# A change to a kernel

A Trainium2 kernel in raw Bass. Each change is traced through the code before it is run; then its result is given, and at the end why.

## The inputs

From the reference program:

~~~python
D_MODEL = 1024
BATCH = 1
SEQ = 256
DEPTH = 1
CHUNK = 64
Q_BLOCK = 128
RWKV_WIDTH = D_MODEL // 2
RWKV_HEAD = 64
RWKV_HEADS = RWKV_WIDTH // RWKV_HEAD
DECAY_LORA = 64
AAA_LORA = 64
GATE_LORA = 128
DIFF_WIDTH = D_MODEL - RWKV_WIDTH
DIFF_HEAD = 64
DIFF_HEADS = DIFF_WIDTH // (2 * DIFF_HEAD)
MEM_LEN = 256
XATTN_HEADS = 4
XATTN_HEAD = D_MODEL // XATTN_HEADS
N_EXPERTS = 32
TOP_K = 4
D_FF = D_MODEL
SWIGLU_LIMIT = 7.0
SWIGLU_ALPHA = 1.702
MOE_BLOCK = 256
NORM_EPS = 1e-5
GN_EPS = 64e-5
RWKV_COL_SIZES = (RWKV_WIDTH, RWKV_WIDTH, RWKV_WIDTH, DECAY_LORA, AAA_LORA, GATE_LORA)
SHIFT_COLS = sum(RWKV_COL_SIZES)
IN_COLS = SHIFT_COLS + 3 * DIFF_WIDTH
kernel_name = "hybrid_rwkv7_diffattn_moe_block"
_drawn_inputs = setup_inputs
def setup_inputs(seed: int = 0) -> dict:
    key = jax.random.key(seed)
    ks = iter(jax.random.split(key, 40))
    L, D, E, F = DEPTH, D_MODEL, N_EXPERTS, D_FF
    nrm = lambda shape, s: jax.random.normal(next(ks), shape, jnp.float32) * s
    ratio = jnp.linspace(0.0, 1.0, RWKV_WIDTH, dtype=jnp.float32)
    return {
        "x": nrm((BATCH, SEQ, D), 1.0),
        "mem": nrm((BATCH, MEM_LEN, D), 1.0),
        "norm1_g": 1.0 + nrm((L, D), 0.02),
        "w_in": nrm((L, D, IN_COLS), D ** -0.5),
        "mu_shift": jax.random.uniform(next(ks), (L, SHIFT_COLS), jnp.float32),
        "w0": (-6.5 + 5.0 * ratio ** 0.9)[None, :] + nrm((L, RWKV_WIDTH), 0.1),
        "w2": nrm((L, DECAY_LORA, RWKV_WIDTH), 0.1 * DECAY_LORA ** -0.5),
        "a0": nrm((L, RWKV_WIDTH), 0.1),
        "a2": nrm((L, AAA_LORA, RWKV_WIDTH), AAA_LORA ** -0.5),
        "g2": nrm((L, GATE_LORA, RWKV_WIDTH), GATE_LORA ** -0.5),
        "k_k": 0.85 + nrm((L, RWKV_WIDTH), 0.02),
        "k_a": 1.0 + nrm((L, RWKV_WIDTH), 0.02),
        "r_k": nrm((L, RWKV_HEADS, RWKV_HEAD), 0.1),
        "lnx_g": 1.0 + nrm((L, RWKV_WIDTH), 0.02),
        "lnx_b": nrm((L, RWKV_WIDTH), 0.02),
        "lam_q1": nrm((L, DIFF_HEAD), 0.1),
        "lam_k1": nrm((L, DIFF_HEAD), 0.1),
        "lam_q2": nrm((L, DIFF_HEAD), 0.1),
        "lam_k2": nrm((L, DIFF_HEAD), 0.1),
        "subln_g": 1.0 + nrm((L, 2 * DIFF_HEAD), 0.02),
        "w_out": nrm((L, D, D), D ** -0.5),
        "norm2_g": 1.0 + nrm((L, D), 0.02),
        "mem_norm_g": 1.0 + nrm((L, D), 0.02),
        "wq_x": nrm((L, D, D), D ** -0.5),
        "wkv_x": nrm((L, D, 2 * D), D ** -0.5),
        "wo_x": nrm((L, D, D), D ** -0.5),
        "norm3_g": 1.0 + nrm((L, D), 0.02),
        "router_w": nrm((L, D, E), D ** -0.5),
        "router_b": nrm((L, E), 0.01),
        "moe_w1": nrm((L, E, D, 2 * F), D ** -0.5),
        "moe_b1": nrm((L, E, 2 * F), 0.01),
        "moe_w2": nrm((L, E, F, D), F ** -0.5),
        "moe_b2": nrm((L, E, D), 0.01),
        "final_g": 1.0 + nrm((D,), 0.02),
    }
def setup_inputs(seed=0):
    import zlib
    import numpy as np
    out = dict(_drawn_inputs(seed))
    spreads = {}
    factors = {'w2': 4.234,
     'k_k': 4.781,
     'k_a': 2.906,
     'lnx_g': 2.67,
     'norm2_g': 5.141,
     'mem_norm_g': 4.244,
     'moe_b1': 38.543,
     'moe_b2': 44.625,
     'final_g': 8.089,
     'norm3_g': 3.971,
     'router_b': 8.0}
    for name, (base, spread) in spreads.items():
        noise = np.random.default_rng([zlib.crc32(name.encode()), seed]).standard_normal(out[name].shape)
        drawn = base * np.exp(spread * noise) if base else spread * noise
        out[name] = __import__('jax').numpy.asarray(drawn.astype(out[name].dtype))
    for name, factor in factors.items():
        out[name] = (out[name] * factor).astype(out[name].dtype)
    return out
~~~

## The kernel

This version passes the check below. Parts that the changes do not touch are left out, as marked.

~~~python
import itertools
from contextlib import ExitStack
import concourse.bass as bass
from concourse import mybir
F32 = mybir.dt.float32
BF16 = mybir.dt.bfloat16
I32 = mybir.dt.int32
U32 = mybir.dt.uint32
ALU = mybir.AluOpType
ACT = mybir.ActivationFunctionType
AX = mybir.AxisListType
P = 128
T = 256
# ... lines 14 to 17 left out
NH = 8
NP = NH // 2
# ... lines 20 to 64 left out
def program(nc, a, out):
    with ExitStack() as ctx:
        def sb(name, shape, dt=F32):
            return ctx.enter_context(nc.sbuf_tensor(name, shape, dt))
        sems = {}
        def sem(name):
            if name not in sems:
                sems[name] = ctx.enter_context(nc.semaphore(name))
            return sems[name]
        ring = sb("ring", [P, RING, SLOT])
        NF = 25088
        arena = sb("arena", [P, NF])
# ... lines 77 to 119 left out
        Zr = cut(E0, NT, NH, 2 * HD)
        Vn, Bn, Kn = (cut(E0 + 2048 + 1024 * n, NT, RW) for n in range(3))
        Zf = cut(E0 + 5120, NT, NH, 2 * HD)
        LGMH = side(4, NT, NH, 4 * CH)
        XTb = side(8, NT, NH, CH)
        Z1 = side(9, NT, NH, P)
        Lsb = side(9, NT, NH, CH)
        Z2 = cut(BK0, NT, NH, P)
        PhiPsi = side(8, NCH, NP, 2 * HD)
        kmT = side(10, KC, T)
        memT = side(3, KC, T)
        memN = side(4, NT, D)
        vm = side(11, NT, D)
        soft = [side(5, 2, 512)] + [side(11, 2, 2, 512)[:, n] for n in range(2)]
        St = cut(BK0, NCH, NP, HD)
        RhT = cut(BT0, NP, T)
        Y0 = cut(KT0, NT, RW)
        Yn = cut(P0 + 1024, NT, RW)
        lamv = cut(GT0 + 256, 4, HD)
        lora = cut(QD0 + 2048, RW)
        g2s = cut(QD0 + 2560, RW)
        atT = [cut(P0 + 2048 + 512 * n, 512) for n in range(2)]
        L16, X16, w16 = (cut(E0 + 5120 + 256 * n, SUB, SUB) for n in range(3))
        rk = cut(E0 + 6144, NP, T)
        krs, kra, krb = (cut(KT0 + 256 * n, T) for n in range(3))
        odn = cut(XT0, NT, RW)
        dsq = cut(P0 + 3072, 512)
        osq, ysq = cut(XT0 + 1024, P), side(11, HD)
        squares, squares2 = cut(P0, D), cut(P0 + D, D)
        sd = cut(P0 + 3072, NP, HD)
        bv = rT
        qx = cut(E0, KC, T)
        x2T = cut(E0 + 2048, KC, T)
        oT = cut(E0 + 2048, KC, T)
        px = [cut(P0 + 1024 * n, 2, 2, T) for n in range(XH // 2)]
        pxT = [cut(AR0 + 1024 * n, NT, 2, T) for n in range(XH // 2)]
        x3T = cut(P0, KC, T)
        squares3, squares4 = cut(E0 + 2 * SLOT, 3 * WCOL), cut(P0 + SLOT, WCOL)
        R0 = E0 + 6144
        lg = cut(R0, NT, E)
        rt = cut(R0 + 64, 64)
        rest = cut(R0 + 128, NT, E)
        ge = cut(R0 + 192, NT, E)
        mask = cut(R0 + 256, NT, E)
        gate = cut(R0 + 320, NT, E)
        queue = cut(R0 + 384, NT, E)
        onehot = cut(R0 + 960, BLK)
        b1a = cut(R0 + 448, 512)
        M0 = P0
        xe, xeT, gg, sg, ll, yy = (cut(M0 + 512 * n, 512) for n in range(6))
        ac, acT = sg, gg
        sel = cut(M0 + 3072, NT, BLK)
        selg = cut(M0 + 3200, NT, P)
        iota1, lim = cut(M0 + 3456, BLK), cut(M0 + 3520, 2)
        flat = lambda v: v.rearrange("p a b -> p (a b)")
        gg2, sg2, acT2 = (side(5, 3 * 512)[:, 512 * n:512 * (n + 1)] for n in range(3))
        ac2 = sg2
        units = [flat(ring[:, 4 * u:4 * u + 4, :]) for u in range(3)] + [cut(XT0, UNIT), cut(BT0, UNIT)]
        y = units[2][:, 0:NT * D].rearrange("p (i d) -> p i d", i=NT)
        ident = sb("ident", [P, P])
        extra = sb("extra", [P, SLOT])
        masks = extra[:, 0:512].rearrange("p (a b) -> p a b", a=4)
        onesbd, keep = extra[:, 512:640], extra[:, 640:896]
        hselT = extra[0:NH, 896:1408].rearrange("p (a b) -> p a b", a=NP)
        hsel = extra[:, 1408:1440].rearrange("p (a b) -> p a b", a=NP)
        dst_ = extra[:, 1440:1504]
        diagonal = extra[:, 1568:1696].rearrange("p (a b) -> p a b", a=4)
        tail, dec = (extra[:, 1504 + 32 * n:1536 + 32 * n].rearrange("p (a b) -> p a b", a=NP) for n in range(2))
        post = sb("post", [P, NT, PASSES + 1, E])
        iota = sb("iota", [P, P])
        iotaE = sb("iotaE", [P, E])
        tri = sb("tri", [P, P])
        ones = sb("ones", [P, P])
        identE = sb("identE", [P, E + 1])
        prm = sb("prm", [P, NROWS])
        rws = sb("rws", [P, KC, E])
        GT = rws[:, :, :].rearrange("p a b -> p (a b)")
        spare = (extra, cut(AR0, SLOT))
        fing = cut(AR0, D)
        def piece(k, m):
            p = k % (2 * SLOTS + 1)
            if p == 2 * SLOTS:
                return spare[m][:, :]
            at = (2 * (p % 2) + m) * SLOT
            return units[p // 2][:, at:at + SLOT]
        def slot_of(n):
            return n if n < SLOTS else (n - 1) % SLOTS
        rbs = sb("rbs", [P, E])
# ... lines 208 to 213 stand in the diff
        ix8 = sb("ix8", [P, NT, 8], U32)
        npass = sb("npass", [1, 1], I32)
        blocks = nc.dram_tensor("blocks", (2, P // SUB, NT * NH, SUB, SUB), F32, kind="Internal").ap()
        filled = [sem(f"bank{b}_filled") for b in range(8)]
        drained = [sem(f"bank{b}_drained") for b in range(8)]
        where, count = {}, [0] * 8
        def place(name, bank):
            assert name not in where
            count[bank] += 1
            where[name] = (bank, count[bank])
        def chunk(label, bank=None):
            place(label, ORDER.index(label) % 2 if bank is None else bank)
        place("x_factors", 2)
        chunk("in2")
        chunk("in3")
        place("mem_factors", 3)
        chunk("in6", 4)
        chunk("in0")
        place("ksum", 6)
        chunk("in1")
        for n in range(2):
            place(f"lw{n}", 2 + n)
            place(f"la{n}", 4 + n)
            place(f"lg{n}", 6 + n)
        chunk("in4")
        for n in range(2):
            place(f"kb{n}", 2 + n)
        for n in (5, 7, 8, 9, 10):
            chunk(f"in{n}")
        for q in range(2):
            place(f"L{q}", 6 + q)
        for q in range(4):
            place(f"nat0{q}", 2 + q)
        for i in range(NT):
            for q in range(2):
                place(f"LGMH{i}{q}", (6, 4)[i] + q)
        for q in range(4):
            place(f"nat1{q}", 2 + q)
        for n in range(2):
            place(f"bo{n}", 4 + n)
        UNITS = [(0, (0, 1, 2, 3)), (1, (0, 1)), (1, (2, 3))]
        place("sc00", 2)
        place("sc01", 3)
        chunk("in11")
        for i in range(NT):
            place(f"MV{i}", 6 + i)
        for nm in ("z1", "z2"):
            for g in range(4):
                place(f"{nm}{g}", 2 + g)
        chunk("in12")
        for g in range(4):
            place(f"z3{g}", 2 + g)
        chunk("kv0")
        for c in range(4):
            place(f"Rh{c}", 2 + c)
        for i in range(NT):
            place(f"yz{i}", 6 + i)
        for u in (1, 2):
            place(f"sc{u}0", 0)
            place(f"sc{u}1", 1)
        for u in range(3):
            place(f"at{u}", 2)
            place(f"od{u}", 3)
        for c in range(NCH - 1):
            place(f"PP{c}", (4, 5, 6, 7)[c % 4])
        for i in range(NT):
            place(f"Y{i}0", 0)
            place(f"Y{i}1", 1)
            for c in range(4 * i, min(4 * i + 4, NCH - 1)):
                if c:
                    place(f"S{c}", 6 + c % 2)
        chunk("kv1", 4)
        chunk("kv2", 5)
        for i in range(NT):
            place(f"odT{i}", 2 + i)
        chunk("kv3")
        chunk("kv4")
        chunk("kv5")
        for i in range(NT):
            place(f"ynT{i}", 2 + i)
# ... lines 294 to 332 left out
        def product(eng, name):
            b, k = where[name]
            eng.wait_ge(filled[b], k)
            return ps[:, b, :]
# ... lines 337 to 351 left out
        def gbc(name, n0, n):
            r = ROW[name] + n0
            return prm[:, r:r + n].unsqueeze(2).to_broadcast([P, n, P])
        block = ctx.enter_context(nc.Block())
        @block.sync
        def _(sp):
# ... lines 358 to 482 left out
                        else:
                            load(n)
                    for half in range(2):
                        if half:
                            released_again(0)
                        for m in range(2):
                            quarter(SLOTS, half, m)
                    for n in range(SLOTS + 1, FIRST):
                        released_again((2 * n + 1 - 11) // 2)
                        for half in range(2):
                            if n == FIRST - 1 and half:
                                for m in range(2):
                                    quarter(n, half, m)
                            else:
                                half_unit(n, half)
                    for n in range(FIRST, UNITS_ALL - PAIR):
                        released_again(n - SLOTS)
                        load(n)
                    for n in load_last():
                        released_again(n - SLOTS)
            sp.dma_start(fing[:, :], a["final_g"].unsqueeze(0).to_broadcast([P, D])).then_inc(sem("fing_in"), 16)
            for c in range(2):
                sp.wait_ge(sem("y0_ready"), c + 1)
                sp.dma_start(out[0, 0:P, c * 512:(c + 1) * 512], y[:, 0, c * 512:(c + 1) * 512]).then_inc(sem("out_written"), 16)
            sp.wait_ge(sem("out_written"), 32)
            sp.wait_ge(sem("out1_written"), 32)
        @block.gpsimd
        def _(pool):
            g = nc.gpsimd
            n = [0]
            def link(ins):
                n[0] += 1
                ins.then_inc(sem("pool_step"), 1)
                pool.wait_ge(sem("pool_step"), n[0])
            link(g.memset(ident[:, :], 0.0))
            link(g.affine_select(out=ident[:, :], in_=ident[:, :], compare_op=ALU.not_equal, fill=1.0, base=0,
                                 pattern=[[-1, P]], channel_multiplier=1))
            pool.sem_inc(sem("ident_ready"), 1)
            g.memset(ones[:, :], 1.0).then_inc(sem("ones_ready"), 1)
            link(g.memset(onesbd[:, :], 1.0))
            link(g.affine_select(out=onesbd[:, 0:HD], in_=onesbd[:, 0:HD], compare_op=ALU.is_ge, fill=0.0, base=HD - 1,
                                 pattern=[[0, HD]], channel_multiplier=-1))
            link(g.affine_select(out=onesbd[:, HD:P], in_=onesbd[:, HD:P], compare_op=ALU.is_ge, fill=0.0, base=-HD,
                                 pattern=[[0, HD]], channel_multiplier=1))
            link(g.memset(keep[:, :], 1.0))
            link(g.memset(keep[:, 0:T:CH], 0.0))
            link(g.memset(masks[:, :, :], 1.0))
            for m in range(4):
                v = masks[:, m, :].rearrange("p (c t) -> p c t", t=CH)
                link(g.affine_select(out=v, in_=v, compare_op=ALU.is_ge, fill=0.0, base=0,
                                     pattern=[[-CH, P // CH], [0, CH]], channel_multiplier=1))
                link(g.affine_select(out=v, in_=v, compare_op=ALU.is_ge, fill=0.0, base=CH - 1 if m else SUB - 1,
                                     pattern=[[CH, P // CH], [0, CH]], channel_multiplier=-1))
                if m:
                    w = masks[:, m, :]
                    link(g.affine_select(out=w, in_=w, compare_op=ALU.is_ge, fill=0.0, base=-1 if m == 2 else 0,
                                         pattern=[[1, P]], channel_multiplier=-1))
                else:
                    link(g.affine_select(out=v, in_=v, compare_op=ALU.is_ge, fill=0.0, base=-SUB,
                                         pattern=[[0, P // CH], [1, CH]], channel_multiplier=0))
            for r in range(P // CH):
                link(g.tensor_copy(diagonal[r * CH:(r + 1) * CH, :, :], masks[r * CH:(r + 1) * CH, :, r * CH:(r + 1) * CH]))
            link(g.memset(tri[:, :], 1.0))
            link(g.affine_select(out=tri[:, :], in_=tri[:, :], compare_op=ALU.is_ge, fill=0.0, base=-1,
                                 pattern=[[1, P]], channel_multiplier=-1))
            link(g.iota(iota[:, :].rearrange("p (a b) -> p a b", a=2), [[0, 2], [1, BLK]], base=0, channel_multiplier=0,
                        allow_small_or_imprecise_dtypes=True))
            link(g.iota(iotaE[:, :], [[1, E]], base=0, channel_multiplier=0, allow_small_or_imprecise_dtypes=True))
            link(g.memset(hsel[:, :, :], 0.0))
            for j in range(NP):
                link(g.memset(hsel[0:HD, j, 2 * j:2 * j + 1], 1.0))
                link(g.memset(hsel[HD:P, j, 2 * j + 1:2 * j + 2], 1.0))
            link(g.memset(hselT[:, :, :], 0.0))
            hv = hselT[:, :, :].rearrange("p j (q c) -> p j q c", q=2)
            link(g.affine_select(out=hv, in_=hv, compare_op=ALU.not_equal, fill=1.0, base=0,
                                 pattern=[[-2, NP], [-1, 2], [0, HD]], channel_multiplier=1))
            link(g.memset(identE[:, :], 0.0))
            for q in range(4):
                link(g.affine_select(out=identE[:, 0:E], in_=identE[:, 0:E], compare_op=ALU.not_equal, fill=1.0, base=-q * E,
                                     pattern=[[-1, E]], channel_multiplier=1))
# ... lines 563 to 570 stand in the diff
        @block.scalar
        def _(act):
            s = nc.scalar
            n = [0]
            def link(ins):
                n[0] += 1
                ins.then_inc(sem("act_step"), 1)
                act.wait_ge(sem("act_step"), n[0])
            def sumsq(src, col):
                for i in range(NT):
                    link(s.activation(squares[:, :], src[:, i, :], ACT.Square, accum_out=st[:, col + i:col + i + 1]))
                act.sem_inc(sem("stat_ready"), 1)
            act.wait_ge(sem("ones_ready"), 1)
            link(s.activation(st[:, 63:64], ones[:, 0:1], ACT.Square))
            act.wait_ge(sem("x0_in"), 16)
            s.activation(squares[:, :], h[:, 0, :], ACT.Square, accum_out=st[:, 2:3]).then_inc(sem("x_stat_ready"), 1)
            act.wait_ge(sem("x_stat_ready"), 1)
            act.wait_ge(sem("mem_in"), 16)
            sumsq(memN, 0)
            def copy(dst, name, view=None):
                src = product(act, name)
                drain(s.activation(dst, view(src) if view else src, ACT.Copy), name)
            two = lambda v: v.rearrange("p (a b) -> p a b", a=2)
            def unshifted(m):
                if m in UNSCALED:
                    act.wait_ge(sem("products_scaled"), UNSCALED.index(m) + 1)
                src = two(product(act, f"in{m}"))
                for q in range(2):
                    j = 2 * m + q
                    s.activation(pT[:, j, :], src[:, q, :], ACT.Identity, scale=mu1[:, j:j + 1]).then_inc(sem("unshifted_ready"), 1)
            act.wait_ge(sem("mu_ready"), 1)
            for m in UNSCALED:
                unshifted(m)
            act.wait_ge(sem("shifted_ready"), 3)
            s.activation(pT[0:64, 12, :], pT[0:64, 12, :], ACT.Tanh).then_inc(sem("lora_x_ready"), 1)
            s.activation(pT[:, 13, :], pT[:, 13, :], ACT.Tanh, scale=0.5).then_inc(sem("gd_tanh_ready"), 1)
            unshifted(0)
            unshifted(1)
            for m in range(2):
                for (z, dst, b0) in (("lw", lw, 0), ("la", aa, 4)):
                    src = two(product(act, f"{z}{m}"))
                    for q in range(2):
                        j = 2 * m + q
                        ins = s.activation(dst[:, j, :], src[:, q, :], ACT.Tanh, bias=w0h[:, b0 + j:b0 + j + 1], scale=0.5)
                        if q == 0:
                            link(ins)
                    drain(ins, f"{z}{m}")
                act.wait_ge(sem("lam_sum_ready"), 1)
                copy(gT[:, 2 * m:2 * m + 2, :], f"lg{m}", two)
            unshifted(4)
            act.wait_ge(sem("cs_ready"), 1)
            s.activation(t1[:, :, :], cs[:, :, :], ACT.Exp).then_inc(sem("exp_ready"), 1)
            s.activation(dec[:, :, :], tail[:, :, :], ACT.Exp).then_inc(sem("exp_ready"), 1)
            act.wait_ge(sem("ex_ready"), 1)
            s.activation(lw[:, :, :], lw[:, :, :], ACT.Exp).then_inc(sem("exp_ready"), 1)
            unshifted(5)
            act.wait_ge(sem("t1_free"), 1)
            s.activation(t1[:, :, :], cs[:, :, :], ACT.Exp, scale=-1.0).then_inc(sem("exp_ready"), 1)
            act.wait_ge(sem("rest_ready"), 1)
            s.activation(t3[:, :, :], t3[:, :, :], ACT.Exp).then_inc(sem("exp_ready"), 1)
            copy(qd[:, 0:2, :], "in7", two)
            for q in range(2):
                copy(Lsb[:, :, q:NH:2, :], f"L{q}", lambda v: v[:, 0:T].rearrange("p (i h k) -> p i h k", i=NT, h=NP))
                taken(act, f"L{q}")
            for j in range(P // SUB):
                cols = slice(SUB * j % CH, SUB * j % CH + SUB)
                act.dma_start(blocks[0, j].rearrange("q a b -> a q b"),
                              Lsb[SUB * j:SUB * j + SUB, :, :, cols].rearrange("a i h b -> a (i h) b"))\
                   .then_inc(sem("L_blocks_out"), 16)
            def natural_rows(i):
                copy(Zr[:, i, :, 0:HD], f"nat{i}0", lambda v: v.rearrange("p (h k) -> p h k", h=NH))
                copy(Vn[:, i, :], f"nat{i}1")
            copy(qd[:, 2:4, :], "in8", two)
            act.wait_ge(sem("L_blocks_out"), 16 * (P // SUB))
            act.dma_start(L16[:, :, :], blocks[0].rearrange("j q a b -> (j q) a b")).then_inc(sem("L16_in"), 16)
            natural_rows(0)
            copy(kd[:, 0:2, :], "in9", two)
            natural_rows(1)
            act.wait_ge(sem("X16_ready"), 1)
            act.wait_ge(sem("const_ready"), 1)
# ... lines 651 to 686 left out
            for i in range(NT):
                copy(Zr[:, i, :, HD:P], f"MV{i}", lambda v: v.rearrange("p (h k) -> p h k", h=NH))
# ... lines 689 to 717 left out
            for hh in range(NH):
# ... lines 719 to 813 left out
        def _(pe):
# ... lines 815 to 858 left out
            def factors(nm, diag):
                pe.wait_ge(sem(f"{nm}_diag_ready"), 1)
                o = begin(pe, f"{nm}_factors")
                for i in range(NT):
                    ins = t.matmul(o[:, i * P:(i + 1) * P], ones[:, :], diag[:, i, :], start=True, stop=True)
# ... lines 864 to 882 left out
            o = begin(pe, "ksum")
            for j in range(NP):
                ins = t.matmul(o[0:NH, 0:T], hsel[:, j, :], t2[:, j, :], start=(j == 0), stop=(j == NP - 1))
            done(ins, "ksum")
# ... lines 887 to 905 left out
            pe.wait_ge(sem("knorm_ready"), 1)
            for m in range(2):
                o = begin(pe, f"kb{m}")
                for q in range(2):
                    ins = t.matmul(o[:, q * T:(q + 1) * T], hselT[:, 2 * m + q, :], krs[0:NH, :], start=True, stop=True)
# ... lines 911 to 985 left out
            for i in range(NT):
# ... lines 987 to 990 left out
                for hh in range(NH):
# ... lines 992 to 1026 left out
            for i in range(NT):
                o = begin(pe, f"yz{i}")
                for hh in range(NH):
# ... lines 1030 to 1038 left out
            def states(i):
                chunks = [c for c in range(4 * i, 4 * i + 4) if c < NCH - 1]
                os_ = {c: begin(pe, f"PP{c}") for c in chunks}
                for j in range(NP):
                    for step, c, q in itertools.product(range(3), chunks, range(2)):
# ... lines 1044 to 1051 left out
                        if step == 2 and hh == NH - 1:
# ... lines 1053 to 1218 left out
            t.matmul(pos[:, E:2 * E], ones[:, :], mask[:, 0, :], start=True, stop=False)
# ... lines 1220 to 1222 left out
            for b in range(4):
                t.matmul(ps[:, b, :].rearrange("p (a t) -> p a t", a=2), unit_rows[:, 0:P], unit_rows.unsqueeze(1).to_broadcast([P, 2, T]),
# ... lines 1225 to 1236 left out
            t.matmul(most[0:1, 0:E], ones[:, 0:1], mask[:, 0, :], start=True, stop=False)
            done(t.matmul(most[0:1, 0:E], ones[:, 0:1], mask[:, 1, :], start=False, stop=True), "most")
# ... lines 1239 to 1414 left out
        def _(dve):
            v = nc.vector
            n = [0]
            def link(ins):
                n[0] += 1
                ins.then_inc(sem("dve_step"), 1)
                dve.wait_ge(sem("dve_step"), n[0])
# ... lines 1422 to 1426 left out
            def rsqrt(y, x, s1, s2):
                link(v.tensor_scalar(s1, x, -0.5, None, ALU.mult))
                link(v.tensor_scalar(y.bitcast(I32), x.bitcast(I32), -0.5, 1597463007.0, ALU.mult, ALU.add))
                for _ in range(3):
                    link(v.tensor_tensor(s2, y, y, ALU.mult))
                    link(v.tensor_tensor(s2, s2, s1, ALU.mult))
                    link(v.scalar_tensor_tensor(out=y, in0=s2, scalar=1.5, in1=y, op0=ALU.add, op1=ALU.mult))
            def rstd(c0, c1, width, eps):
                x = st[:, c0:c1]
                link(v.tensor_scalar(x, x, 1.0 / width, eps, ALU.mult, ALU.add))
                rsqrt(x, x, wk[:, 0:c1 - c0], wk[:, 32:32 + c1 - c0])
            def spread(nm, c0, diag):
                rstd(c0, c0 + NT, D, EPS)
                for i in range(NT):
                    ins = v.tensor_scalar(diag[:, i, :], ident[:, :], st[:, c0 + i:c0 + i + 1], None, ALU.mult)
                ins.then_inc(sem(f"{nm}_diag_ready"), 1)
            def scale_turned(nm, dst, g, then):
                o = product(dve, f"{nm}_factors")[:, 0:T]
                for k in range(KC):
                    r = ROW[g] + k
                    ins = v.scalar_tensor_tensor(out=dst[:, k, :], in0=dst[:, k, :], scalar=prm[:, r:r + 1], in1=o,
                                                 op0=ALU.mult, op1=ALU.mult)
                    then(k, ins)
            dve.wait_ge(sem("rows_in"), 16)
            for k in range(KC):
                if k in (0, 2, 4):
                    dve.wait_ge(sem(f"xT_part{k // 2}_in"), 16)
                r = ROW["norm1_g"] + k
                v.tensor_scalar(gx[:, k, :], xT[:, k, :], prm[:, r:r + 1], None, ALU.mult).then_inc(sem("gx_ready"), 1)
            dve.wait_ge(sem("x1_in"), 16)
            v.scalar_tensor_tensor(out=squares2[:, :], in0=h[:, 1, :], scalar=1.0, in1=h[:, 1, :], op0=ALU.mult, op1=ALU.mult,
                                   accum_out=st[:, 3:4]).then_inc(sem("x1_stat_ready"), 1)
            dve.wait_ge(sem("x1_stat_ready"), 1)
            dve.wait_ge(sem("x_stat_ready"), 1)
            dve.wait_ge(sem("ident_ready"), 1)
            spread("x", 2, xdiag)
            link(v.tensor_scalar(mu1[:, :], prm[:, ROW["mu_shift"]:ROW["mu_shift"] + 14], -1.0, 1.0, ALU.mult, ALU.add))
            dve.sem_inc(sem("mu_ready"), 1)
            link(v.tensor_scalar(w0h[:, :], prm[:, ROW["w0"]:ROW["w0"] + 8], 0.5, None, ALU.mult))
            dlink(v.tensor_copy(fx[:, :], product(dve, "x_factors")[:, 0:T]), "x_factors")
            def scale_products(m):
                o = two(product(dve, f"in{m}"))
                link(v.tensor_tensor(o, o, fx[:, :].unsqueeze(1).to_broadcast([P, 2, T]), ALU.mult))
                dve.sem_inc(sem("products_scaled"), 1)
            scale_products(2)
            dve.wait_ge(sem("gx_ready"), KC)
            v.tensor_tensor(xT[:, :, :], gx[:, :, :], fx[:, :].unsqueeze(1).to_broadcast([P, KC, T]), ALU.mult)\
             .then_inc(sem("xT_ready"), 1)
            scale_products(3)
            dve.wait_ge(sem("stat_ready"), 1)
            spread("mem", 0, mdiag)
            dve.wait_ge(sem("const_ready"), 1)
            shifts = [0]
            def shift(m):
                src = two(product(dve, f"in{m}"))
                shifts[0] += 1
                dve.wait_ge(sem("unshifted_ready"), 2 * shifts[0])
                for q in range(2):
                    j = 2 * m + q
                    mu = prm[:, ROW["mu_shift"] + j:ROW["mu_shift"] + j + 1]
                    ins = v.scalar_tensor_tensor(out=pT[:, j, 1:T], in0=src[:, q, 0:T - 1], scalar=mu, in1=pT[:, j, 1:T],
                                                 op0=ALU.mult, op1=ALU.add)
                    if q == 0:
                        link(ins)
                dlink(ins, f"in{m}")
                dve.sem_inc(sem("shifted_ready"), 1)
            pr = lambda nm, j: prm[:, ROW[nm] + j:ROW[nm] + j + 1]
            shift(2)
            shift(3)
            for j in range(NP):
                ins = v.tensor_scalar(kk[:, j, :], kT[:, j, :], pr("k_k", j), None, ALU.mult)
            link(ins)
            link(v.tensor_tensor(t2[:, :, :], kk[:, :, :], kk[:, :, :], ALU.mult))
            dve.sem_inc(sem("kksq_ready"), 1)
            dve.wait_ge(sem("memT_in"), 16)
            scale_turned("mem", memT, "mem_norm_g",
                         lambda k, ins: drain(ins, "mem_factors") if k == KC - 1 else None)
            taken(dve, "mem_factors")
            dve.sem_inc(sem("memT_ready"), 1)
            scale_products(6)
            shift(6)
            dve.wait_ge(sem("gd_tanh_ready"), 1)
            link(v.tensor_scalar(pT[:, 13, :], pT[:, 13, :], 0.5, 0.5, ALU.mult, ALU.add))
            dve.sem_inc(sem("gd_ready"), 1)
            dve.wait_ge(sem("lam_in"), 16)
            for m in range(2):
                link(v.tensor_tensor(lamv[:, 2 * m, :], lamv[:, 2 * m, :], lamv[:, 2 * m + 1, :], ALU.mult))
                link(v.reduce_sum(lam[:, m:m + 1], lamv[:, 2 * m, :], AX.X))
            dve.sem_inc(sem("lam_sum_ready"), 1)
# ... lines 1516 to 1523 stand in the diff
            link(v.tensor_scalar(lw[:, :, :], lw[:, :, :], 1.0, 0.5 * NEG_EXP_HALF, ALU.add, ALU.mult))
            for j in range(NP):
                ins = v.tensor_tensor_scan(cs[:, j, :], keep[:, :], lw[:, j, :], 0.0, ALU.mult, ALU.add)
            link(ins)
            link(v.tensor_copy(tail[:, :, :], cs[:, :, CH - 1:T:CH]))
            dve.sem_inc(sem("cs_ready"), 1)
            link(v.tensor_tensor(lw[:, :, :], cs[:, :, :], lw[:, :, :], ALU.subtract))
            dve.sem_inc(sem("ex_ready"), 1)
            cs4 = cs[:, :, :].rearrange("p j (c t) -> p j c t", t=CH)
            t34 = t3[:, :, :].rearrange("p j (c t) -> p j c t", t=CH)
            for m in range(2):
                taken(dve, f"la{m}")
            link(v.tensor_scalar(aa[:, :, :], aa[:, :, :], 0.5, 0.5, ALU.mult, ALU.add))
            for m in range(2):
                o = two(product(dve, f"kb{m}"))
                kv = kk[:, 2 * m:2 * m + 2, :]
                dlink(v.tensor_tensor(kv, o, kv, ALU.mult), f"kb{m}")
            dve.wait_ge(sem("exp_ready"), 1)
            for j in range(NP):
                ins = v.tensor_tensor(AR[:, j, :, 1, :], two(rT[:, j, :]), two(t1[:, j, :]), ALU.mult)
            link(ins)
            dve.sem_inc(sem("t1_free"), 1)
            shift(4)
            product(dve, "lg1")
            for j in range(NP):
                ins = v.tensor_tensor(t34[:, j], tail[:, j, :].unsqueeze(2).to_broadcast([P, NCH, CH]), cs4[:, j], ALU.subtract)
            link(ins)
            dve.sem_inc(sem("rest_ready"), 1)
            for j in range(NP):
                link(v.tensor_scalar(KT[:, j, :], aa[:, j, :], 1.0, pr("k_a", j), ALU.subtract, ALU.mult))
                link(v.scalar_tensor_tensor(out=kT[:, j, :], in0=KT[:, j, :], scalar=1.0, in1=kT[:, j, :], op0=ALU.add, op1=ALU.mult))
            link(v.tensor_tensor(aa[:, :, :], kk[:, :, :], aa[:, :, :], ALU.mult))
            dve.wait_ge(sem("exp_ready"), 3)
            for j in range(NP):
                link(v.scalar_tensor_tensor(out=AR[:, j, :, 0, :], in0=two(kk[:, j, :]), scalar=-1.0, in1=two(lw[:, j, :]),
                                            op0=ALU.mult, op1=ALU.mult))
            dve.wait_ge(sem("exp_ready"), 4)
            link(v.tensor_tensor(BT[:, :, :], aa[:, :, :], t1[:, :, :], ALU.mult))
            dve.sem_inc(sem("ab_ready"), 1)
            shift(5)
            link(v.tensor_tensor(KT[:, :, :], kT[:, :, :], t1[:, :, :], ALU.mult))
            dve.wait_ge(sem("exp_ready"), 5)
            link(v.tensor_tensor(Bd[:, :, :], aa[:, :, :], t3[:, :, :], ALU.mult))
            link(v.tensor_tensor(Kd[:, :, :], kT[:, :, :], t3[:, :, :], ALU.mult))
            dve.sem_inc(sem("t3_free"), 1)
            dve.sem_inc(sem("ops_ready"), 1)
            for j in range(NP):
                ins = v.scalar_tensor_tensor(out=rk[:, j, :], in0=rT[:, j, :], scalar=pr("r_k", j), in1=kT[:, j, :],
                                             op0=ALU.mult, op1=ALU.mult)
            link(ins)
            dve.sem_inc(sem("rk_ready"), 1)
            def natural_rows(i):
                o = product(dve, f"nat{i}2")
                drain(v.tensor_copy(Bn[:, i, :], o), f"nat{i}2")
                o = product(dve, f"nat{i}3")
                drain(v.tensor_copy(Kn[:, i, :], o), f"nat{i}3")
            def masked(i):
                kept = diagonal[:, :, :].rearrange("p a b -> p (a b)").unsqueeze(1).to_broadcast([P, NP, 4 * CH])
                for q in range(2):
                    o = product(dve, f"LGMH{i}{q}").rearrange("p (j n) -> p j n", j=NP)
                    drain(v.tensor_tensor(LGMH[:, i, q:NH:2, :], o, kept, ALU.mult), f"LGMH{i}{q}")
            natural_rows(0)
            masked(0)
            masked(1)
            dve.wait_ge(sem("L16_in"), 16)
            dve.wait_ge(sem("X16_unit"), 1)
            for r in range(1, SUB):
                link(v.tensor_tensor(w16[:, 0:r, 0:r], X16[:, 0:r, 0:r], L16[:, r:r + 1, 0:r].to_broadcast([P, r, r]), ALU.mult))
                link(v.reduce_sum(X16[:, 0:r, r:r + 1], w16[:, 0:r, 0:r], AX.X))
            dve.sem_inc(sem("X16_ready"), 1)
            natural_rows(1)
            for m in range(2):
                o = two(product(dve, f"bo{m}"))
                dlink(v.tensor_tensor(bv[:, 2 * m:2 * m + 2, :], o, vT[:, 2 * m:2 * m + 2, :], ALU.mult), f"bo{m}")
            link(v.tensor_scalar(lam[:, 5:6], prm[:, ROW["subln_g"]:ROW["subln_g"] + 1], 1.0 - LAMBDA_INIT, None, ALU.mult))
            dve.sem_inc(sem("sub_gain_ready"), 1)
            def score_max(u):
                i, heads = UNITS[u]
                w = P * (i + 1)
                nh = len(heads)
# ... lines 1604 to 1649 left out
            def centre(i):
                yv = Yn[:, i, :].rearrange("p (h k) -> p h k", h=NH)
                link(v.reduce_sum(st[:, 40 + 8 * i:48 + 8 * i], yv, AX.X))
                link(v.tensor_scalar(st[:, 40 + 8 * i:48 + 8 * i], st[:, 40 + 8 * i:48 + 8 * i], 1.0 / HD, None, ALU.mult))
                link(v.tensor_tensor(yv, yv, st[:, 40 + 8 * i:48 + 8 * i].unsqueeze(2).to_broadcast([P, NH, HD]), ALU.subtract))
# ... lines 1655 to 1660 left out
            for c in range(1, NCH - 1):
                taken(dve, f"PP{c}")
                link(v.tensor_tensor(sd[:, :, :], St[:, c, :, :], dec[:, :, c:c + 1].to_broadcast([P, NP, HD]), ALU.mult))
# ... lines 1664 to 1679 left out
            link(v.reduce_sum(st[:, 24:32], dsq[:, :].rearrange("p (h k) -> p h k", h=NH), AX.X))
            dve.wait_ge(sem("ysq_ready"), 1)
            rstd(16, 32, HD, GN_EPS)
            for i in range(NT):
                yv = Yn[:, i, :].rearrange("p (h k) -> p h k", h=NH)
                link(v.tensor_tensor(yv, yv, st[:, 16 + 8 * i:24 + 8 * i].unsqueeze(2).to_broadcast([P, NH, HD]), ALU.mult))
# ... lines 1686 to 1730 left out
            for m in range(XH // 2):
                for i in range(NT):
# ... lines 1733 to 1735 left out
                    link(v.tensor_tensor(px[m][:, i, :, :], px[m][:, i, :, :], xst[:, col:col + 2].unsqueeze(2).to_broadcast([P, 2, T]), ALU.mult))
# ... lines 1737 to 1747 left out
            v.tensor_copy(onehot[:, :], identE[:, 0:1].to_broadcast([P, BLK])).then_inc(sem("onehot_ready"), 1)
            dve.wait_ge(sem("router_in"), 32)
            r = ROW["norm3_g"]
            v.tensor_tensor(rws[:, :, :], rws[:, :, :], prm[:, r:r + KC].unsqueeze(2).to_broadcast([P, KC, E]), ALU.mult)\
# ... lines 1752 to 1799 left out
            link(v.tensor_tensor(gate[:, :, :], ge[:, :, :], rt[:, 20:22].unsqueeze(2).to_broadcast([P, NT, E]), ALU.mult))
            v.tensor_copy(selg[:, :, :].rearrange("p i (q c) -> p i q c", q=2)[:, :, :, 0:E],
                          gate[:, :, :].unsqueeze(2).to_broadcast([P, NT, 2, E])).then_inc(sem("gates_ready"), 1)
# ... lines 1803 to 1810 left out
            gains = prm[:, r:r + KC].rearrange("p (c m) -> p m c", c=2).unsqueeze(3).to_broadcast([P, 4, 2, BLK])
# ... lines 1812 to 1826 left out
            def swiglu(it, e, gg, sg, ac):
# ... lines 1828 to 1830 left out
                v.tensor_copy(onehot[:, :], identE[:, bass.ds(e + 1, 1)].to_broadcast([P, BLK])).then_inc(sem("onehot_ready"), 1)
# ... lines 1832 to 1923 left out
~~~

## The check

Each version is built for the chip and then run in the instruction-level simulator with its race detector on. The run must end, and the outputs must be finite and agree with the reference within bounds. A version can fail by a data race, a semaphore race, a deadlock, NaN or inf, wrong values, a read of memory that it has not written, or a refusal by the build. The simulator fills memory that was never written with NaN and refuses most reads of bytes that still belong to an earlier tile. The race detector takes semaphore waits and drains, with what follows from them, as order. Queue order serves between TensorE's matmuls and transposes, except in the row-tile case below; on another engine it does not order a compute instruction's write after an earlier compute instruction's read, whatever the distance. It also counts as data races, when nothing orders them, two engines on one PSUM bank and 32-partition quadrant, reads included; two matmuls from different row tiles of one tiling mode into one bank and quadrant; and two Pool instructions in which different Q7 cores both read or both write the same 16 partitions, the cores being counted from each operand's start partition. A wait on an engine's compute instruction covers its earlier compute instructions. Most reads of SBUF or PSUM bytes last written under another tensor's name are refused, padding included.

## Change 1, to the kernel above

~~~diff
--- before.py
+++ after.py
@@ -208,6 +208,7 @@
         mu1 = sb("mu1", [P, SHIFT // P])
         w0h = sb("w0h", [P, 8])
         st = sb("st", [P, 64])
+        power = sb("power", [P, 1])
         lam = sb("lam", [P, 8])
         xst = sb("xst", [P, 32])
         wk = sb("wk", [P, 64])
@@ -563,8 +564,10 @@
                 link(g.affine_select(out=identE[:, E:E + 1], in_=identE[:, E:E + 1], compare_op=ALU.not_equal, fill=1.0, base=-q * E,
                                      pattern=[[0, 1]], channel_multiplier=1))
             link(g.memset(XTb[:, :, :, :], 0.0))
+            link(g.memset(power[:, :], -0.5))
             pool.sem_inc(sem("const_ready"), 1)
-            product(pool, "ksum")
+            pool.wait_ge(sem("ksum_taken"), 1)
+            g.tensor_tensor(krs[0:NH, :], krs[0:NH, :], power[0:NH, :].to_broadcast([NH, T]), ALU.pow).then_inc(sem("knorm_ready"), 1)
             link(g.memset(X16[:, :, :], 0.0))
             g.affine_select(out=X16[:, :, :], in_=X16[:, :, :], compare_op=ALU.not_equal, fill=1.0, base=0,
                             pattern=[[1, SUB], [-1, SUB]], channel_multiplier=0).then_inc(sem("X16_unit"), 1)
@@ -1516,8 +1519,7 @@
             shift(0)
             o = product(dve, "ksum")
             dlink(v.tensor_scalar(krs[0:NH, :], o[0:NH, 0:T], 1e-24, None, ALU.max), "ksum")
-            rsqrt(krs[0:NH, :], krs[0:NH, :], kra[0:NH, :], krb[0:NH, :])
-            dve.sem_inc(sem("knorm_ready"), 1)
+            dve.sem_inc(sem("ksum_taken"), 1)
             shift(1)
             for m in range(2):
                 taken(dve, f"lw{m}")
~~~

### Trace

1. The hunks, in order.
   - Hunk 1 allocates `power`, `[P, 1]` F32 in SBUF, under its own name.
   - Hunk 2 (Pool) adds a linked memset of `power` to -0.5. It replaces `product(pool, "ksum")` with `pool.wait_ge(sem("ksum_taken"), 1)`. It adds an in-place `g.tensor_tensor` with `ALU.pow` on `krs[0:NH, :]`, which increments `knorm_ready`.
   - Hunk 3 (DVE) removes the `rsqrt` call over `krs`, `kra`, `krb` and the DVE's increment of `knorm_ready`. It adds `dve.sem_inc(sem("ksum_taken"), 1)`.

2. Space and names. `power` holds one fp32 per partition, 4 bytes plus any padding. The full total cannot be formed, since `RING` and `SLOT` are in omitted lines; growth is tiny. The only read of `power` is `power[0:NH, :].to_broadcast([NH, T])`. The linked memset writes all 128 rows first under that name, and `link` makes Pool wait on `pool_step` after it. Initialization closes.

3. Is the operand legal on Pool? GPSIMD cannot access PSUM, as the Trainium skill's PSUM page states. The new operands are `krs`, `cut(KT0, T)` in the arena, and `power`, both SBUF; the PSUM operand `o` stays in the DVE's `tensor_scalar`. Output and first input are `[8, 256]`, and the second is `[8, 1]` broadcast to `[8, 256]`, all F32 from partition 0. The Trainium skill does not list which ALU operations GPSIMD's tensor_tensor accepts, so `ALU.pow` keeps some residual build risk; nothing printed refuses it.

4. Values. The DVE writes `max(o, 1e-24)`, so every base is positive. At the floor, `1e-24 ** -0.5` is 1e12, finite in fp32. For a base of 64 the result is 0.125, the inverse root that `rsqrt` approximated. Exactly rows 0 to 7 are written, powered and read by the matmul `krs[0:NH, :]`. Neither NaN nor a changed formula follows.

5. Does Pool read `krs` before the DVE's write lands? The write is `dlink(v.tensor_scalar(krs[0:NH, :], ...), "ksum")`, then `dve.sem_inc(sem("ksum_taken"), 1)`. A bare sequencer increment does not prove completion, so the body of `dlink` decides, and lines 1422-1426 are omitted. Its printed uses show the role: after `dlink(..., f"in{m}")`, `shift` publishes `shifted_ready` by a bare increment for ACT's in-place Tanh, and the old `rsqrt` read `krs` straight after this very call. Both need a completion wait inside `dlink`. With that, `ksum_taken` reaches 1 only after the write.

6. Pool's own neighbours. The pow follows the linked `power` memset and the DVE wait. It is not itself linked; the next instruction is `link(g.memset(X16[:, :, :], 0.0))`, in a separate cut at `E0 + 5376`, against `krs` at `KT0`. Could different Q7 cores clash? Every operand here starts at partition 0, so rows 0 to 7 belong to core 0 throughout, and the memset's cores keep their own rows. In-place elements are read and written by the one instruction. No dependent Pool access follows unordered in the printed lines.

7. What did the removed `product` order? It made Pool wait for bank 6's `ksum` fill before clearing `X16`. The DVE still executes `o = product(dve, "ksum")` before its write, and Pool waits on the following `ksum_taken`. The old order therefore survives transitively, and later. Bank 6 is still drained by `dlink` under `ksum`, so `lg0` gets its release as before.

8. `knorm_ready` now has one increment, on Pool's completion; PE waits for 1 before `kb0` and `kb1`. `ksum_taken` has one increment and one printed wait. No rival increment is seen.

9. Can later `KT` writes catch `krs`? The DVE now proceeds into `shift(1)` with the pow pending. It writes `KT[:, j, :]` only after both `product(dve, f"kb{m}")` trips, m = 0 and m = 1. Each needs a PE matmul behind `knorm_ready`, hence a finished pow and finished PE reads of `krs`. The dropped scratch `kra`, `krb` has no remaining printed reader before `KT` is written. This closes.

10. Is there a cycle? Pool increments `const_ready` before blocking on `ksum_taken`, so the DVE's earlier `dve.wait_ge(sem("const_ready"), 1)` passes. `shift(0)` is the fourth shift and needs `unshifted_ready` at 8, which ACT gives from inputs 2, 3, 6 and 0 without `knorm_ready`. PE issues `ksum` before its `knorm_ready` wait. `X16_unit` comes later, but the DVE waits for it only after the `kb` work. No backward edge appears.

11. Weighing: the riskiest access is Pool's in-place `krs` update. It is closed before by `pool.wait_ge(sem("ksum_taken"), 1)` and after by `pe.wait_ge(sem("knorm_ready"), 1)`. The residue is acceptance of `ALU.pow` on Pool. The forecast is a pass.

Verdict before the run: it passes the check (chance of passing: 86 in 100).

### Result

The version passed the check.

## Why change 1 passed

A near version produced NaN or inf:

~~~text
NonfiniteError: arena has 23 nonfinite elements, 0.71875%
~~~

From that version to this one:

~~~diff
--- before.py
+++ after.py
@@ -209,4 +209,5 @@
         w0h = sb("w0h", [P, 8])
         st = sb("st", [P, 64])
+        power = sb("power", [P, 1])
         lam = sb("lam", [P, 8])
         xst = sb("xst", [P, 32])
@@ -564,7 +565,8 @@
                                      pattern=[[0, 1]], channel_multiplier=1))
             link(g.memset(XTb[:, :, :, :], 0.0))
+            link(g.memset(power[:, :], -0.5))
             pool.sem_inc(sem("const_ready"), 1)
             pool.wait_ge(sem("ksum_taken"), 1)
-            g.tensor_tensor(krs[0:NH, :], krs[0:NH, :], ones[0:NH, 0:1].to_broadcast([NH, T]), ALU.pow).then_inc(sem("knorm_ready"), 1)
+            g.tensor_tensor(krs[0:NH, :], krs[0:NH, :], power[0:NH, :].to_broadcast([NH, T]), ALU.pow).then_inc(sem("knorm_ready"), 1)
             link(g.memset(X16[:, :, :], 0.0))
             g.affine_select(out=X16[:, :, :], in_=X16[:, :, :], compare_op=ALU.not_equal, fill=1.0, base=0,
~~~

The easiest place to break is the exponent operand. `krs` holds the floored sum of squares per head, and `kb` spreads it so that `v.tensor_tensor(kv, o, kv, ALU.mult)` scales `kk`. That needs the inverse root, so the exponent must be -0.5: `link(g.memset(power[:, :], -0.5))` writes it, and `link` waits for completion before the pow reads `power[0:NH, :]`.

The near version has the same instruction, engine and semaphores but takes `ones[0:NH, 0:1]`, which `g.memset(ones[:, :], 1.0)` fills. A power of 1.0 leaves the sum of squares itself, so `kk` is multiplied by its squared norm rather than divided by its norm. Values derived from `kk` go into `AR`, `BT` and `Bd`, and the products built on them likely overflow; the message names `arena`, with 23 nonfinite elements, but no instruction.

The rule comes from the code: `x ** -0.5` replaces the removed `rsqrt`, and the floor `1e-24` keeps it at most about 1e12. Order holds through `ksum_taken` before the pow and `knorm_ready`, incremented by the pow itself, after it.

The trace in hindsight. The forecast was right. Step 4 decides the values: a positive floored base and an exponent of -0.5 give the inverse root, 0.125 for 64; the near run shows what another exponent does. Steps 5, 7 and 9 close the ordering of `krs`. Recounted: `shift(0)` follows shifts 2, 3 and 6, so its wait is 8.

Step 5 rests on the left-out body of `dlink`, inferred from its uses; step 6 takes `X16` and `krs` as separate although the offsets `E0` and `KT0` are left out; step 10 needs the left-out `UNSCALED`. The result settles step 3's doubt for this check: `ALU.pow` on Pool was accepted by the build and simulator. A chip run was not run.

To carry over. When a reciprocal square root becomes a pow with a tensor exponent, check the value that fills the exponent and the floor on the base, as well as the waits either side of the in-place update on the new engine.
